# A change to a kernel

A Trainium2 kernel in Tile. Each change is traced through the code before it is run; then its result is given, and at the end why.

## The inputs

From the reference program:

~~~python
D_MODEL = 1024
BATCH = 1
SEQ = 256
DEPTH = 2
GRID_W = 64
CTX_LEN = 256
MIX_HALF = D_MODEL // 2
RET_HEADS = 4
RET_DV = MIX_HALF // RET_HEADS
RET_DK = RET_DV // 2
RET_DECAY_BASE = 5
GLA_HEADS = 4
GLA_DV = MIX_HALF // GLA_HEADS
GLA_DK = GLA_DV // 2
GLA_GATE_RANK = 16
GLA_GATE_TAU = 16.0
SCAN_CHUNK = 64
RET_QK = RET_HEADS * RET_DK
RET_V = RET_HEADS * RET_DV
GLA_QK = GLA_HEADS * GLA_DK
GLA_V = GLA_HEADS * GLA_DV
EVEN_SPLITS = (RET_QK, RET_QK, RET_V, RET_V, GLA_QK, GLA_QK, GLA_V, GLA_V, 2 * GLA_GATE_RANK)
EVEN_PROJ = 2 * RET_QK + 2 * RET_V + 2 * GLA_QK + 2 * GLA_V + 2 * GLA_GATE_RANK
ATT_HEAD_DIM = 64
ATT_Q_HEADS = D_MODEL // ATT_HEAD_DIM
ATT_GROUP = 4
ATT_KV_HEADS = ATT_Q_HEADS // ATT_GROUP
WINDOW = 128
ATT_BLOCK = 128
ATT_QW = ATT_Q_HEADS * ATT_HEAD_DIM
ATT_KVW = ATT_KV_HEADS * ATT_HEAD_DIM
ATT_PROJ = ATT_QW + 2 * ATT_KVW
ROPE_BASE = 10000.0
D_FF = 4 * D_MODEL
DEEPNORM_ALPHA = (2.0 * DEPTH) ** 0.25
LN_EPS = 1e-5
RMS_EPS = 1e-6
def setup_inputs(seed=0):
    out = dict(first_inputs(seed))
    for name, value in second_inputs(seed + 1).items():
        if name != "x":
            out[name + "_2"] = value
    return out
def setup_inputs(seed=0):
    import zlib
    import numpy as np
    out = dict(_drawn_inputs(seed))
    spreads = {}
    factors = {'ev_gla_gk_b': 8.0,
     'ev_gla_norm_g': 8.0,
     'od_sink': 8.0,
     'norm1_g_2': 4.004,
     'norm2_g_2': 7.382,
     'lb_logits_2': 7.178,
     'rec_out_g_2': 8.0,
     'q_norm_g_2': 8.0,
     'k_norm_g_2': 8.0,
     'idx_k_norm_g_2': 6.263,
     'idx_k_norm_b_2': 7.14,
     'attn_out_g_2': 8.0,
     'b_rg_2': 8.0,
     'b_re_2': 28.753}
    for name, (base, spread) in spreads.items():
        noise = np.random.default_rng([zlib.crc32(name.encode()), seed]).standard_normal(out[name].shape)
        drawn = base * np.exp(spread * noise) if base else spread * noise
        out[name] = __import__('jax').numpy.asarray(drawn.astype(out[name].dtype))
    for name, factor in factors.items():
        out[name] = (out[name] * factor).astype(out[name].dtype)
    return out
~~~

## The kernel

This version passes the check below. Parts that the changes do not touch are left out, as marked.

~~~python
import math
from contextlib import ExitStack
import numpy as np
import concourse.bass as bass
import concourse.tile as tile
from concourse import mybir
F32 = mybir.dt.float32
F32R = mybir.dt.float32r
BF = mybir.dt.bfloat16
I32 = mybir.dt.int32
AF = mybir.ActivationFunctionType
OP = mybir.AluOpType
# ... lines 13 to 18 left out
def shape_constants():
# ... lines 20 to 53 left out
    for h in (64, 32, 16, 8, 4, 2, 1):
        base = (i // (2 * h)) * 2 * h
        last = base + h - 1
        second = i > last
        a = i[:, None]
        m_ = np.where(second[None, :], (a > last[None, :]) & (a <= i[None, :]), (a > i[None, :]) & (a <= last[None, :]))
        lev.append(m_)
        msk.append((base[:, None] == base[None, :]) & ~second[:, None] & second[None, :])
    msk.append(np.eye(128))
# ... lines 63 to 80 left out
COFF = {}
# ... lines 82 to 88 left out
def emit(tc, I, out, taps=None, stop=None):
# ... lines 90 to 95 left out
    pe, ve, ac, po, sy = nc.tensor, nc.vector, nc.scalar, nc.gpsimd, nc.sync
    cp = st.enter_context(tc.tile_pool(name="const", bufs=1))
# ... lines 98 to 106 left out
    def pst(tag, shape=(128, 512)):
        return psum["pool"].tile(list(shape), F32, name=nm(tag + "_"), tag=tag, bufs=psum["tags"][tag])
# ... lines 109 to 120 left out
    def mt(tag, shape=(128, 512), dt=F32):
        return misc["pool"].tile(list(shape), dt, name=nm(tag + "_"), tag=tag, bufs=misc["tags"][tag])
# ... lines 123 to 135 left out
    def mmps(shape=(128, 512)):
        return pst("g", shape)
    def xps(shape=(128, 512)):
        return pst("x", shape)
# ... lines 140 to 165 left out
    def rsqrt(o, i, eps, scale=None):
        if scale is None:
            ve.tensor_scalar(o, i, eps, None, op0=OP.add)
        else:
            ve.tensor_scalar(o, i, scale, eps, op0=OP.mult, op1=OP.add)
# ... lines 171 to 204 left out
    class Opnd:
        def __init__(self, ntok, nk=8):
# ... lines 207 to 209 left out
            self.hi = [h4() for _ in range(g)]
            self.lo = [h4() for _ in range(g)]
# ... lines 212 to 217 left out
            g, j = divmod(k, self.per)
            return self._v(self.hi[g])[:, j:j + nk, c0:c1], self._v(self.lo[g])[:, j:j + nk, c0:c1]
        def __getitem__(self, k):
            return self.pair(k)
    def kview(w2d, k0, nk, c0, ncol):
        return w2d[k0 * 128:(k0 + nk) * 128, c0:c0 + ncol].rearrange("(k p) f -> p k f", p=128)
    def c128(c):
        return slice(c * 128, (c + 1) * 128)
    def mm3(ps, ah, al, bh, bl, start, stop):
        pe.matmul(ps, ah, bh, start=start, stop=False)
        pe.matmul(ps, ah, bl, start=False, stop=False)
        pe.matmul(ps, al, bh, start=False, stop=stop)
    def gemm_f(w2d, c0, ncol, aT, ntok, evac, pairs=False):
        nm_ = ncol // 128
        ps = [mmps((128, ntok)) for _ in range(nm_)]
        for half in range(2):
            w = wsplit(wload(kview(w2d, half * 4, 4, c0, ncol)), pairs)
            for m in range(nm_):
                ms = slice(m * 128, (m + 1) * 128)
                for k in range(4):
                    ah, al = aT[half * 4 + k]
                    mm3(ps[m], w[k][0][:, ms], w[k][1][:, ms], ah[:, :ntok], al[:, :ntok],
                        half == 0 and k == 0, half == 1 and k == 3)
                if half == 1:
                    evac(m, ps[m])
    def mm_t(ps, aT, tsl, k, w, start, stop, cs=slice(None)):
        ah, al = aT[k]
        pe.matmul(ps, ah[:, tsl], w[0][:, cs], start=start, stop=False)
        pe.matmul(ps, ah[:, tsl], w[1][:, cs], start=False, stop=False)
        pe.matmul(ps, al[:, tsl], w[0][:, cs], start=False, stop=stop)
    def gemm_t(w2d, c0, ncol, aT, toks, evac):
        ps = {t: mmps((128, ncol)) for t in toks}
        for half in range(2):
            w = wsplit(wload(kview(w2d, half * 4, 4, c0, ncol)))
            for t in toks:
                for k in range(4):
                    mm_t(ps[t], aT, c128(t), half * 4 + k, w[k], half == 0 and k == 0, half == 1 and k == 3)
                if half == 1:
                    evac(t, ps[t])
    crow = t1()[:24, :128]
    ac.dma_start(crow[0:8], I["c"].rearrange("b (k p) -> (b k) p", p=128))
    ac.dma_start(crow[8:16], I["c_ctx"].rearrange("(k p) -> k p", p=128))
    ac.dma_start(crow[16:24], I["c_2"].rearrange("b (k p) -> (b k) p", p=128))
    csil = t1()[:24, :128]
    act(csil, crow, AF.Silu)
    cps = xps((128, 24))
    pe.transpose(cps, csil, ident[:24, :24])
    cT1 = cp.tile([128, 8, 32], F32, name="cT1")
    cT2 = cp.tile([128, 8, 32], F32, name="cT2")
    po.memset(cT1, 0.0)
    po.memset(cT2, 0.0)
    ve.tensor_copy(cT1[:, :, 0], cps[:, 0:8])
    ve.tensor_copy(cT1[:, :, 1], cps[:, 8:16])
    ve.tensor_copy(cT2[:, :, 0], cps[:, 16:24])
    brA = cp.tile([96, 128], F32, name="brA")
    brB = cp.tile([48, 128], F32, name="brB")
    ac.dma_start(brA, I["b_mod"].rearrange("i (j p) -> (i j) p", p=128))
    ac.dma_start(brB, I["b_ada_2"].rearrange("i (j p) -> (i j) p", p=128))
# ... lines 276 to 285 stand in the diff
                      skip_group_check=True, tile_position=(0, 32 * a))
        for half in range(2):
            v = wload(kview(w2d, half * 4, 4, blk * 512, 512))
            for k in range(4):
                for a in range(4):
                    pe.matmul(ps[32 * a:32 * a + 32, :], cT[:, half * 4 + k, :], v[:, k, c128(a)], start=False,
                              stop=half == 1 and k == 3, skip_group_check=True, tile_position=(0, 32 * a))
# ... lines 293 to 311 stand in the diff
    for s, nme in enumerate(("x", "ctx")):
        for a in range(2):
            t_ = t4()
            ac.dma_start(t_, I[nme][0, a * 128:(a + 1) * 128, :])
            xin.append(t_)
    def affine_split(ps, dst, k, nk, c0, n, sc, bi):
        h = t2()
        hv = h[:, :nk * n].rearrange("p (a b) -> p a b", a=nk)
        for j in range(nk):
            act(hv[:, j], ps[:, j], AF.Identity, scale=sc[:, k + j:k + j + 1], bias=bi[:, k + j:k + j + 1])
        hi, lo = dst.span(k, nk, c0, c0 + n)
        split(hv, hi, lo, heng=ve)
    def transpose_in(srcs, dst, c0, sc, bi, ks=range(0, 8, 2)):
        for k in ks:
            ps = xps((128, 2, 256))
            for j in range(2):
                for a in range(2):
                    pe.transpose(ps[:, j, a * 128:(a + 1) * 128], srcs[a][:, (k + j) * 128:(k + j + 1) * 128], ident)
            affine_split(ps, dst, k, 2, c0, 256, sc, bi)
    W = I["ev_w_in"][0]
    TOK = (0, 1, 2, 3)
    vb = {}
    s1 = cp.tile([128, 2, 8], F32, name="s1_0")
    hT = Opnd(512)
    vps = {t: mmps() for t in TOK}
    for half in range(2):
        mods(0, half)
        mods(0, 2 + half)
        for r in (1, 0):
            ve.tensor_scalar_add(s1[:, r, 4 * half:4 * half + 4], cfm[0][:, r, 8 + 4 * half:12 + 4 * half], 1.0)
            transpose_in(xin[2 * r:2 * r + 2], hT, 256 * r, s1[:, r], vec(0, 0, r), ks=(4 * half, 4 * half + 2))
        w = wsplit(wload(kview(W, half * 4, 4, 2048, 512)))
        for t in TOK:
            for k in range(4):
                mm_t(vps[t], hT, c128(t), half * 4 + k, w[k], half == 0 and k == 0, half == 1 and k == 3)
    for t in TOK:
        if t % 2 == 0:
            big = t4()
        vb[t] = big[:, (t % 2) * 512:(t % 2) * 512 + 512]
        act(vb[t], vps[t], AF.Copy)
    if stop == "h":
        st.close()
        return
    cload_into(t4(), ["gla_f", "gla_b", "below"])
    th = cp.tile([128, 8], F32, name="th")
    ac.dma_start(th, bass.AP(tensor=I["ev_ret_theta"].tensor, offset=I["ev_ret_theta"].offset, ap=[[0, 128], [1, 8]]))
    lg = cp.tile([128, 8], F32, name="lg")
    ex, u, mk, num = sm((128, 8)), sm((128, 8)), sm((128, 8)), sm((128, 8))
    act(ex, th, AF.Exp)
    act(u, ex, AF.Identity, scale=-1.0, bias=one)
    act(lg, u, AF.Ln)
    ve.tensor_scalar(mk, u, 1.0, None, op0=OP.is_equal)
    ve.tensor_sub(num, lg, mk)
    ve.tensor_mul(num, num, ex)
    ve.tensor_scalar(u, u, -1.0, None, op0=OP.add)
    ve.tensor_sub(u, u, mk)
    ve.reciprocal(u, u)
    ve.scalar_tensor_tensor(lg, num, -1.0, u, op0=OP.mult, op1=OP.mult)
# ... lines 370 to 392 left out
    def ev_gate(i):
        def f(t, ps):
            g = e2()
            act(g, ps, AF.Tanh, scale=0.5)
            ve.scalar_tensor_tensor(g, g, 1.0, ps, op0=OP.add, op1=OP.mult)
# ... lines 398 to 400 left out
    def rms_head(o_ps):
# ... lines 402 to 406 left out
        ve.tensor_reduce(ss, sq.rearrange("p (a b) -> p a b", a=4), axis=AX.X, op=OP.add)
        rsqrt(ss, ss, 4e-6, 4.0 / 128)
        return o, ss
    def gate_head(o, ss, gi, gcol, grow, kchunk):
# ... lines 411 to 419 left out
        ps = xps()
# ... lines 421 to 425 left out
    def av_ps(A_x, A_c, v, head):
        o = xps((128, 4, 128))
        hs = slice(head * 128, (head + 1) * 128)
        for t in range(4):
            terms = []
            if t < 2:
                for sb in range(2):
                    terms.append((A_x[:, sb, t * 128:(t + 1) * 128], v[sb][:, hs]))
            for sb in range(2):
                terms.append((A_c[sb][:, t * 128:(t + 1) * 128], v[2 + sb][:, hs]))
# ... lines 436 to 445 left out
    ps = xps()
# ... lines 447 to 455 left out
    for t in range(4):
        zp = xps()
# ... lines 458 to 461 left out
        ve.tensor_scalar(mn, zp, 0.0, None, op0=OP.min)
        ve.scalar_tensor_tensor(nab, mn, 2.0, zp, op0=OP.mult, op1=OP.subtract)
# ... lines 464 to 466 left out
        la.append(mn)
    gemm_f(W, 1536, 512, hT, 512, ev_f(qb, kb, 0.125, 1.0))
    mods_rows(0, 4)
    mods_rows(0, 5)
# ... lines 471 to 474 left out
    for blk in range(2):
        q, k = qb[blk], kb[blk]
        V = []
        for d in range(2):
# ... lines 479 to 484 left out
            for c in (2, 3, 0, 1):
                ps = xps()
                pe.matmul(ps[:, :384], la[c][:, d * 256 + blk * 128:d * 256 + blk * 128 + 128], G, start=True, stop=True)
# ... lines 488 to 502 left out
            V.append((qI, kI, qL, kL, qX, kX))
        for hd in range(2):
            head = 2 * blk + hd
            pr = slice(64 * hd, 64 * hd + 64)
            (fqI, fkI, fqL, fkL, fqX, fkX), (bqI, bkI, bqL, bkL, bqX, bkX) = V
            pc = [xps(), xps()]
            px = xps((128, 2, 256))
            pb = xps((128, 4, 128))
# ... lines 511 to 534 left out
            heads.append(rms_head(o))
# ... lines 536 to 538 left out
    for blk in (6, 8):
        mods(0, blk)
    gemm_f(W, 0, 512, hT, 512, ev_f(qa, ka, 1.0, 0.125))
    for blk in (7, 9):
        mods(0, blk)
    gemm_t(W, 512, 512, hT, TOK, ev_t(va))
    mods_rows(0, 10)
    mods_rows(0, 11)
# ... lines 547 to 551 left out
    def ret_decay(head):
# ... lines 553 to 557 left out
        ve.scalar_tensor_tensor(DI, CT["rdm"], lb, DI, op0=OP.mult, op1=OP.add)
# ... lines 559 to 563 left out
    def ret_scores(head):
        blk, hd = divmod(head, 2)
# ... lines 566 to 570 left out
        for sb in range(2):
            pc = xps()
            pe.matmul(pc, ka[blk][pr, 256 + 128 * sb:384 + 128 * sb], qa[blk][pr, :], start=True, stop=True)
            ve.tensor_mul(Ac[sb][:, :256], pc[:, :256], DX[:, sb, :])
            ve.tensor_mul(Ac[sb][:, 256:], pc[:, 256:], DI[:, sb, :])
        px = xps((128, 2, 256))
        for sb in range(2):
            pe.matmul(px[:, sb, :], ka[blk][pr, 128 * sb:128 * sb + 128], qa[blk][pr, :256], start=True, stop=True)
        ve.tensor_mul(Ax, px, DI)
        att[head] = Ax, Ac
    ret_decay(0)
    ret_scores(0)
    ret_decay(1)
    for head in range(4):
        if head < 3:
            ret_scores(head + 1)
        if head < 2:
            ret_decay(head + 2)
        heads.append(rms_head(av_ps(*att[head], va, head)))
    for h_, (o, ss) in enumerate(heads):
        gate_head(o, ss, 0, h_ * 128, None, h_)
    for k in range(8):
        tap(f"yT{k}", yT[k][0].bitcast(F32))
        tap(f"yL{k}", yT[k][1].bitcast(F32))
    prow = t1()[:64, :128]
    ac.dma_start(prow[0:32], I["ln_g"].rearrange("i j (k p) -> (i j k) p", p=128))
    ac.dma_start(prow[32:64], I["ln_b"].rearrange("i j (k p) -> (i j k) p", p=128))
    ps = xps((128, 64))
    pe.transpose(ps, prow, ident[:64, :64])
    pcol = cp.tile([128, 2, 2, 2, 8], F32, name="pcol")
    ve.tensor_copy(pcol.rearrange("p g i j k -> p (g i j k)"), ps)
    def sc_bias(i, j, cs, cb, name, nrow=2):
        s_ = cp.tile([128, nrow, 8], F32, name=name + "s")
        b_ = cp.tile([128, nrow, 8], F32, name=name + "b")
        for r in range(nrow):
            ve.tensor_scalar_add(b_[:, r], cs[r], 1.0)
            ve.tensor_mul(s_[:, r], b_[:, r], pcol[:, 0, i, j])
            ve.tensor_mul(b_[:, r], b_[:, r], pcol[:, 1, i, j])
            ve.tensor_add(b_[:, r], b_[:, r], cb[r])
        return s_, b_
    s2, b2 = sc_bias(0, 0, [vec(0, 4, r) for r in range(2)], [vec(0, 3, r) for r in range(2)], "ln00")
    def brow1024(src_ap, eng=None):
        t_ = t4()
        (eng or po).dma_start(t_, bass.AP(tensor=src_ap.tensor, offset=src_ap.offset, ap=[[0, 128], [1, 1024]]))
        return t_
    def ln_stats(z, bs, hf):
        ve.bn_stats(bs[:, hf], z[:, hf * 512:(hf + 1) * 512])
    def ln_apply(z, bs):
        mv = sm((128, 4))
        ve.bn_aggr(mv[:, 0:2], bs)
        rsqrt(mv[:, 1:2], mv[:, 1:2], 1e-5)
        ve.tensor_scalar(mv[:, 2:3], mv[:, 0:1], mv[:, 1:2], -1.0, op0=OP.mult, op1=OP.mult)
        ve.tensor_scalar(z[:, 0:512], z[:, 0:512], mv[:, 0:1], mv[:, 1:2], op0=OP.subtract, op1=OP.mult)
        act(z[:, 512:1024], z[:, 512:1024], AF.Identity, scale=mv[:, 1:2], bias=mv[:, 2:3])
    def keep_x(z, rows, dst):
        xn = t4()
        po.tensor_tensor(xn, z, rows[0], op=OP.mult)
        po.tensor_tensor(xn, xn, rows[1], op=OP.add)
        po.dma_start(dst, xn)
    def tok_rows(d, t):
        return d[t * 128:(t + 1) * 128, :]
    def resid_half(ps, z, gate, cs, tmp):
# ... lines 633 to 638 stand in the diff
    g1 = [brow1024(mods_dram[0][r, 2048:3072]) for r in range(2)]
    lnr = [brow1024(I["ln_g"][0, 0]), brow1024(I["ln_b"][0, 0])]
    z, bst = {}, {}
    for t in (2, 3, 0, 1):
        z[t] = t4()
        po.dma_start(z[t], I["x" if t < 2 else "ctx"][0, (t % 2) * 128:(t % 2) * 128 + 128, :])
        bst[t] = sm((128, 2, 6))
    h2T = Opnd(512)
    ps = {t: mmps() for t in (2, 3, 0, 1)}
    for half in (1, 0):
        w = wsplit(wload(kview(Wo, half * 4, 4, 0, 512)))
        for t in (2, 3, 0, 1):
            for k in range(4):
                mm_t(ps[t], yT, c128(t), half * 4 + k, w[k], half == 1 and k == 0, half == 0 and k == 3)
    for t in (2, 3, 0, 1):
        resid_half(ps[t], z[t], g1[t // 2], HF[0], e2())
        ln_stats(z[t], bst[t], 0)
    w = {}
    for half in (1, 0):
        for k, x_ in enumerate(wsplit(wload(kview(Wo, half * 4, 4, 512, 512)))):
            w[half * 4 + k] = x_
    for r in (1, 0):
        for t in (2 * r, 2 * r + 1):
            ps = mmps()
            for j, k in enumerate((4, 5, 6, 7, 0, 1, 2, 3)):
                mm_t(ps, yT, c128(t), k, w[k], j == 0, j == 7)
# ... lines 665 to 670 stand in the diff
    for k in range(8):
        tap(f"h2h{k}", h2T[k][0].bitcast(F32))
        tap(f"h2l{k}", h2T[k][1].bitcast(F32))
# ... lines 674 to 688 stand in the diff
        ve.tensor_mul(s, r, r)
        hi, lo = hid[j]
        split(s, hi, lo)
    W1, W2 = I["mlp_w1"][0], I["mlp_w2"][0]
    acc = {}
    def w1_unit(c, u):
        return wsplit(wload(kview(W1, 0, 8, c * 512 + u * 256, 256)))
    def w1_mm(ps, w, m, sl):
        ms = slice(m * 128, (m + 1) * 128)
        for k in range(8):
            ah, al = h2T[k]
            mm3(ps[:, sl], w[k][0][:, ms], w[k][1][:, ms], ah[:, sl], al[:, sl], k == 0, k == 7)
    def w2_mm(w, hid, t):
        ps = mmps()
        for k in range(4):
            mm_t(ps, hid, c128(t), k, w[k], k == 0, k == 3)
        return ps
    hids = [Opnd(512, nk=4)]
    w = [w1_unit(0, u) for u in range(2)]
    ps = [mmps() for _ in range(4)]
    for sl in (slice(256, 512), slice(0, 256)):
        for j in range(4):
            w1_mm(ps[j], w[j // 2], j % 2, sl)
            if sl.start == 0:
                hidden(ps[j], hids[0], j, 512)
    for c in range(1, 9):
        if c < 8:
            hids.append(Opnd(512, nk=4))
        pw = []
        for u in range(2):
            if c < 8:
                w = w1_unit(c, u)
                for m in range(2):
# ... lines 722 to 728 stand in the diff
                continue
            for t in range(4):
                ps = w2_mm(w, hids[c - 1], t)
                if c == 1 and u == 0:
                    acc[t] = t4()
                if c == 1:
# ... lines 735 to 741 stand in the diff
            for t in (2, 3, 0, 1):
                r = t // 2
                for cs in HF:
                    xr = t2()
# ... lines 746 to 753 stand in the diff
    for r in (1, 0):
        for t in (2 * r, 2 * r + 1):
            bs = sm((128, 2, 6))
            for hf in range(2):
                ps = w2_mm(pw[hf], hids[7], t)
                tmp = e2()
                ve.tensor_mul(tmp, ps, g2[r][:, HF[hf]])
# ... lines 761 to 766 stand in the diff
    for k in range(8):
        tap(f"hh{k}", hT[k][0].bitcast(F32))
        tap(f"hl{k}", hT[k][1].bitcast(F32))
    if stop == "l0":
        st.close()
        return
    identb = cp.tile([128, 128], BF, name="identb")
    ve.tensor_copy(identb, ident)
    cload_into(t4(), ["cosk", "sink", "perm", "wm"])
    wmb = cp.tile([128, 2, 128], BF, name="wmb")
    ve.tensor_copy(wmb.rearrange("p a b -> p (a b)"), CT["wm"])
    sinkr = cp.tile([128, 16], F32, name="sinkr")
    po.dma_start(sinkr, bass.AP(tensor=I["od_sink"].tensor, offset=I["od_sink"].offset, ap=[[0, 128], [1, 16]]))
    nsink = cp.tile([128, 16], F32, name="nsink")
    for cb in range(2):
        ve.tensor_scalar(nsink[:, cb * 8:cb * 8 + 8].rearrange("p (m h) -> p m h", h=2),
                         sinkr[:, cb * 8:cb * 8 + 8].rearrange("p (h m) -> p m h", h=2), -1.0, None, op0=OP.mult)
    W = I["od_w_qkv"][0]
    def rope(raw, dst):
        ps = xps((128, 256))
        pe.matmul(ps, CT["perm"], raw, start=True, stop=True)
        tmp = t1()
        ve.tensor_mul(tmp, ps, CT["sink"])
        po.tensor_mul(dst, raw, CT["cosk"])
        ve.tensor_add(dst, dst, tmp)
    kT = t4()
    vT = t4()
    kraw = t4()
    kvw = sum([wsplit(wload(kview(W, half * 4, 4, 1024, 512))) for half in range(2)], [])
    for r in (1, 0):
        kps = [mmps((128, 256)) for _ in range(2)]
        for m in range(2):
            sl = slice(m * 128, (m + 1) * 128)
            for k in range(8):
                ah, al = hT[k]
                h, l = kvw[k]
                mm3(kps[m], h[:, sl], l[:, sl], ah[:, r * 256:r * 256 + 256], al[:, r * 256:r * 256 + 256],
                    k == 0, k == 7)
            if r:
                act(kT[:, m * 512 + 256:m * 512 + 512], kps[m], AF.Copy)
            else:
                act(kraw[:, m * 512:m * 512 + 256], kps[m], AF.Copy)
                rope(kraw[:, m * 512:m * 512 + 256], kT[:, m * 512:m * 512 + 256])
        for t in (2 * r, 2 * r + 1):
            ps = mmps((128, 256))
            sl = slice(t * 128, (t + 1) * 128)
            for k in range(8):
                mm_t(ps, hT, sl, k, kvw[k], k == 0, k == 7, cs=slice(256, 512))
            act(vT[:, t * 256:t * 256 + 256], ps, AF.Copy)
    kTh, kTl = h4(), h4()
    split(kT, kTh, kTl)
    qT = [(h4(), h4()) for _ in range(2)]
    for cb in range(2):
        def ev_q(m, ps, cb=cb):
            raw = t1()
            act(raw, ps, AF.Copy, scale=0.125)
            q = t1()
# ... lines 824 to 830 left out
    T_ = [dict() for _ in pairs]
# ... lines 832 to 871 left out
        cb, tq, m = pairs[i]
        o = T_[i]["o"] = pst("o", (128, 4, 128)) if m == 0 else T_[i - 1]["o"]
        with tc.high_priority(60):
            for c in range(4):
                for hd in range(2):
                    v0 = c * 256 + (2 * cb + hd) * 64
                    pe.matmul(o[64 * hd:64 * hd + 64, m, :], vT[:, v0:v0 + 64], T_[i]["pT"][:, c, hd], start=c == 0,
                              stop=c == 3, skip_group_check=True, tile_position=(0, 64 * hd))
        if m == 3:
            hi, lo = aT.span(cb * 4, 4, tq * 128, tq * 128 + 128)
            act(hi, o, AF.Copy)
            ve.tensor_sub(lo, o, hi.bitcast(F32))
    N_ = len(pairs)
    a_scores(0)
    a_max(0)
    for i in range(N_ + 1):
        if i + 1 < N_:
            a_scores(i + 1)
        if i < N_:
            a_exp(i)
        if i >= 1:
            a_evac(i - 1)
        if i + 1 < N_:
            a_max(i + 1)
        if i >= 1:
            a_av(i - 1)
        if i < N_:
            a_turn(i)
    psum_tags(g=4, x=4)
    tap("aT0", aT.hi[0].bitcast(F32))
    tap("aT1", aT.hi[1].bitcast(F32))
    W = I["od_w_out"][0]
    def od_out(cb, half):
        r = wr.tile([128, 2048], F32, name=nm("wr_"), tag="wr")
        v = r.rearrange("p (k f) -> p k f", k=4)
        for a in range(2):
            sy.dma_start(v[64 * a:64 * a + 64], bass.AP(
                tensor=W.tensor, offset=W.offset + (half * 512 + a * 256) * 1024 + cb * 512,
                ap=[[1024, 64], [64 * 1024, 4], [1, 512]]))
        return v
    g1 = brow1024(mods_dram[1][0, 2048:3072])
    lnr = [brow1024(I["ln_g"][1, 0]), brow1024(I["ln_b"][1, 0])]
    s2, b2 = sc_bias(1, 0, [vec(1, 4, 0)], [vec(1, 3, 0)], "ln10", nrow=1)
    z, bst = {}, {}
    for t in range(2):
        z[t] = t4()
        po.dma_start(z[t], tok_rows(xres1, t))
        bst[t] = sm((128, 2, 6))
    h2T = Opnd(256)
    xres2 = dp.tile([256, 1024], F32, name="xres2")
    for cb in range(2):
        w = sum([wsplit(od_out(cb, half)) for half in range(2)], [])
        for t in range(2):
            ps = mmps()
            for k in range(8):
                mm_t(ps, aT, c128(t), k, w[k], k == 0, k == 7)
            resid_half(ps, z[t], g1, HF[cb], e2())
            ln_stats(z[t], bst[t], cb)
# ... lines 930 to 935 stand in the diff
    W1, W2 = I["mlp_w1"][1], I["mlp_w2"][1]
    accp = {(t, hf): xps() for t in range(2) for hf in range(2)}
    hids = [None] * 8
    for c in range(9):
        pw = []
        for u in range(2):
            if c < 8:
                if u == 0:
                    hids[c] = Opnd(256, nk=4)
                w = w1_unit(c, u)
                for m in range(2):
                    ps = mmps((128, 256))
                    w1_mm(ps, w, m, slice(0, 256))
                    hidden(ps, hids[c], 2 * u + m, 256)
            if c:
                pw.append(wsplit(wload(kview(W2, (c - 1) * 4, 4, u * 512, 512))))
                if c == 8:
                    continue
                for t in range(2):
                    for k in range(4):
                        mm_t(accp[t, u], hids[c - 1], c128(t), k, pw[u][k], c == 1 and k == 0, False)
    for t in range(2):
        for hf in range(2):
            for k in range(4):
                mm_t(accp[t, hf], hids[7], c128(t), k, pw[hf][k], False, k == 3)
    n_row = t1()[:16, :128]
    ac.dma_start(n_row[0:8], I["norm1_g_2"].rearrange("i (k p) -> (i k) p", p=128))
    ac.dma_start(n_row[8:16], I["norm2_g_2"].rearrange("i (k p) -> (i k) p", p=128))
    ps = xps((128, 16))
    pe.transpose(ps, n_row, ident[:16, :16])
    ncol = cp.tile([128, 16], F32, name="ncol")
    ve.tensor_copy(ncol, ps)
    sB1 = cp.tile([128, 8], F32, name="sB1")
# ... lines 969 to 975 stand in the diff
    xs = []
    def rms_rows(x, sq_to):
        ss = sm((128, 1))
        act(sq_to, x, AF.Square, accum_out=ss)
        rsqrt(ss, ss, 1e-6, 1.0 / 1024)
        return ss
    for a in range(2):
        xr = t4()
        po.dma_start(xr, xres2[a * 128:(a + 1) * 128, :])
        zz = xr
        bs = sm((128, 2, 6))
        for hf in range(2):
            resid_half(accp[a, hf], zz, g2, HF[hf], e2())
            ln_stats(zz, bs, hf)
        ln_apply(zz, bs)
        po.tensor_mul(zz, zz, lnr[0])
        ve.tensor_add(zz, zz, lnr[1])
        x2.append(zz)
        w_ = t4()
# ... lines 995 to 1000 stand in the diff
    if stop == "l1":
        st.close()
        return
    misc_tags(t2=8, E=2, S=1, ro=2, md=10, t1=5)
    W = I["w_in_2"][0]
    lbr = [t2(), t2()]
    for r in range(2):
        ac.dma_start(lbr[r], bass.AP(tensor=I["lb_logits_2"].tensor, offset=I["lb_logits_2"].offset + r * 512,
                                     ap=[[0, 128], [1, 512]]))
    mxl = t2()
    ve.tensor_tensor(mxl, lbr[0], lbr[1], op=OP.max)
    for r in range(2):
        po.tensor_sub(lbr[r], lbr[r], mxl)
        act(lbr[r], lbr[r], AF.Exp)
    po.tensor_add(mxl, lbr[0], lbr[1])
    ve.reciprocal(mxl, mxl)
    po.tensor_mul(lbr[0], lbr[0], mxl)
    ve.tensor_scalar(lbr[1], lbr[0], -1.0, 1.0, op0=OP.mult, op1=OP.add)
    ft, kkt = [None] * 2, [None] * 2
    kF, qF, vv, iqT = t4(), t4(), t4(), t4()
    aqT, akT, av, rgs = t4(), t4(), t4(), t4()
    later = []
    def ev_rf(t, ps):
        sg = t2()
        act(sg, ps, AF.Sigmoid)
        po.tensor_mul(sg, sg, lbr[1])
        f = t2()
        ve.scalar_tensor_tensor(f, sg, 1.0e-19, lbr[0], op0=OP.max, op1=OP.add)
        ve.tensor_scalar(sg, f, -1.0, 1.0, op0=OP.mult, op1=OP.add)
        ft[t], kkt[t] = f, sg
    def ev_rq(m, ps):
        sg = t1()
        act(sg, ps, AF.Sigmoid)
        ve.tensor_mul(qF[:, m * 256:(m + 1) * 256], ps, sg)
    def ev_rg(t, ps):
        sg = t2()
        act(sg, ps, AF.Sigmoid)
        ve.tensor_mul(rgs[:, t * 512:(t + 1) * 512], ps, sg)
    def ev_to(dst):
        return lambda t, ps: act(dst[:, t * 512:(t + 1) * 512], ps, AF.Copy)
    def ev_iq(m, ps):
        act(iqT[:, m * 256:(m + 1) * 256], ps, AF.Copy, scale=0.125)
    def ev_qk(dst, cc):
        def f(t, ps):
            sq = t2()
            act(sq, ps, AF.Square)
            ss = sm((128, 8))
            ve.tensor_reduce(ss, sq.rearrange("p (h d) -> p h d", h=8), axis=AX.X, op=OP.add)
            rsqrt(ss, ss, 1e-6, 1.0 / 64)
            ve.tensor_tensor(sq.rearrange("p (h d) -> p h d", h=8), ps.rearrange("p (h d) -> p h d", h=8),
                             ss[:, :, None].to_broadcast([128, 8, 64]), op=OP.mult)
            def turn():
                p2 = xps((128, 4, 128))
                for m in range(4):
                    pe.transpose(p2[:, m], sq[:, m * 128:(m + 1) * 128], ident)
                act(dst.rearrange("p (m n) -> p m n", m=4)[:, :, t * 128:(t + 1) * 128], p2, AF.Copy,
                    scale=colp[:, cc:cc + 1])
            later.append(turn)
        return f
    PROJ = [("t", 512, ev_rf), ("f", 0, ev_rq), ("t", 1536, ev_rg), ("t", 1024, ev_to(vv)),
            ("f", 3584, ev_iq), ("t", 2048, ev_qk(aqT, 0)), ("t", 2560, ev_qk(akT, 1)), ("t", 3072, ev_to(av))]
    pw, pp = {}, {}
    def p_split(n):
        if n < 2 * len(PROJ):
            g, half = divmod(n, 2)
            kind, c0, _ = PROJ[g]
            src = kview(W, half * 4, 4, c0, 512) if kind == "t" else kview(W, 0, 8, c0 + half * 256, 256)
            pw[n] = wsplit(wload(src), lengs=(ve, po))
    def p_step(n):
# ... lines 1070 to 1072 left out
        w = pw.pop(n)
        if kind == "t":
            if half == 0:
                pp[g] = [mmps() for _ in range(2)]
# ... lines 1077 to 1081 left out
        else:
            for m in range(2):
                ps = mmps((128, 256))
# ... lines 1085 to 1109 left out
    ps = xps((128, 8))
# ... lines 1111 to 1120 left out
    ps = xps((72, 256))
# ... lines 1122 to 1128 left out
    for t in range(2):
        ps = xps((128, 72))
# ... lines 1131 to 1133 left out
        iws.append(iw)
# ... lines 1135 to 1141 left out
        def turn(t=t, n_=n_):
            ps2 = xps((128, 128))
            pe.transpose(ps2, n_, ident)
            act(ikT[:, t * 128:(t + 1) * 128], ps2, AF.Identity, scale=colp[:, 2:3], bias=colp[:, 3:4])
        later.append(turn)
    p_step(3)
    for t in range(2):
        ps = xps((128, 4, 128))
# ... lines 1150 to 1155 left out
    for t in range(2):
# ... lines 1157 to 1159 left out
        lft.append((hi, lo))
# ... lines 1161 to 1169 left out
    ps = xps((8, 384))
# ... lines 1171 to 1176 left out
    O = [mt("ro") for _ in range(2)]
    U = [dict() for _ in range(8)]
# ... lines 1179 to 1193 left out
    def h_scores(u):
        h, t = divmod(u, 2)
        D = U[u]
        ps = pst("s", (128, 8, 128))
# ... lines 1198 to 1203 left out
        ve.tensor_reduce(D["A"], Sm.rearrange("p l n -> p n l"), axis=AX.X, op=OP.add)
        if t == 1:
            px = xps((128, 128))
# ... lines 1207 to 1209 left out
    def h_out(u):
        h, t = divmod(u, 2)
        D = U[u]
        o = xps((128, 128))
# ... lines 1214 to 1221 left out
    def scores(tq):
# ... lines 1223 to 1227 left out
        for gi, grp in enumerate(groups):
            ps = xps((128, per, nk))
# ... lines 1230 to 1235 left out
            for j, hh in enumerate(grp):
                first = admt[:, 0:128] if tq == 0 else admt[:, 128:384]
                ve.scalar_tensor_tensor(sc, r[:, j], iws[tq][:, hh:hh + 1], first if gi == 0 and j == 0 else sc,
                                        op0=OP.mult, op1=OP.add)
# ... lines 1240 to 1280 left out
        ps = pst("t", (128, 4, 128))
# ... lines 1282 to 1288 left out
    def rec_out(t):
# ... lines 1290 to 1292 left out
        ve.tensor_reduce(ss, sq.rearrange("p (a b) -> p a b", a=4), axis=AX.X, op=OP.add)
# ... lines 1294 to 1299 left out
    T_ = [dict() for _ in pairs]
    den = {tq: sm((128, 8)) for tq in range(2)}
    oo = {}
    def d_scores(i):
# ... lines 1304 to 1306 left out
        for hd in range(2):
            s_ = pst("s", (128, nk))
            T_[i]["s"].append(s_)
# ... lines 1310 to 1345 left out
    def att_out(tq):
# ... lines 1347 to 1355 left out
        ve.tensor_reduce(ss, sq, axis=AX.X, op=OP.add)
# ... lines 1357 to 1364 left out
    def o_mm(half, t, cb):
        if half == 0:
            ops[t, cb] = mmps()
# ... lines 1368 to 1377 left out
    def router_in():
        po.memset(ones, 1.0)
        ve.tensor_tensor(wgs, wg, sB2[:, :, None].to_broadcast([128, 8, 20]), op=OP.mult)
        ps = pst("s", (128, 20))
# ... lines 1382 to 1402 left out
            router_in()
        if i in (1, 2):
            ow_split(0, i - 1)
        if i in (4, 5, 6):
            o_mm(0, 1 - (i - 4) // 2, i % 2)
        if i == 5:
            att_out(1)
        if i in (5, 6):
            ow_split(1, i - 5)
    x3 = x2
    def x3_add(t, cb):
        cs = HF[cb]
        tmp = t2()
        ve.tensor_mul(tmp, ops[t, cb], g1[:, cs])
        ve.tensor_add(x3[t][:, cs], x3[t][:, cs], tmp)
    att_out(0)
    for t in (1, 0):
        for cb in range(2):
            if (t, cb) not in ops:
                o_mm(0, t, cb)
            o_mm(1, t, cb)
            x3_add(t, cb)
    tap("x3", x3[0])
    if stop == "mix":
        st.close()
        return
    def logits_in(t):
        ss = sm((128, 4))
        w_ = t4()
        for hf in range(2):
            act(w_[:, HF[hf]], x3[t][:, HF[hf]], AF.Square, accum_out=ss[:, hf:hf + 1])
        ve.tensor_tensor(ss[:, 2:3], ss[:, 0:1], ss[:, 1:2], op=OP.add)
        rsqrt(ss[:, 2:3], ss[:, 2:3], 1e-6, 1.0 / 1024)
        ve.tensor_scalar(w_[:, HF[0]], x3[t][:, HF[0]], ss[:, 2:3], None, op0=OP.mult)
        act(w_[:, HF[1]], x3[t][:, HF[1]], AF.Copy, scale=ss[:, 2:3])
        for g in range(2):
            ps = pst("s", (128, 4, 128))
            for j in range(4):
                pe.transpose(ps[:, j], w_[:, c128(4 * g + j)], ident)
            if g:
                ve.tensor_copy(hmT[:, 4 * g:4 * g + 4, c128(t)], ps)
            else:
                act(hmT[:, 4 * g:4 * g + 4, c128(t)], ps, AF.Copy)
        lps[t] = pst("t" if t else "o", (128, 20))
        for k in range(8):
            pe.matmul(lps[t], hmT[:, k, c128(t)], wgs[:, k], start=k == 0, stop=k == 7)
        hi, lo = h4(), h4()
        split(w_, hi, lo)
        po.dma_start(xs_dram[t * 128:(t + 1) * 128, :], w_)
        return hi, lo
    hmT_ = [t4() for _ in range(2)]
    class HmT:
        def __getitem__(self, ix):
            p, k, c = ix
            if isinstance(k, slice):
                return hmT_[k.start // 4].rearrange("p (k n) -> p k n", k=4)[p, :, c]
            return hmT_[k // 4].rearrange("p (k n) -> p k n", k=4)[p, k % 4, c]
# ... lines 1460 to 1465 stand in the diff
    R_ = t2(F32, (128, 400))
    off = 0
    def rv(*shape):
        nonlocal off
        n = int(np.prod(shape))
        v = R_[:, off:off + n]
        off += n
        if len(shape) == 2:
            v = v.rearrange("p (a b) -> p a b", a=shape[0])
        elif len(shape) == 3:
            v = v.rearrange("p (a b c) -> p a b c", a=shape[0], b=shape[1])
        return v
    tie = CT["tie"][:, 0:8].rearrange("p (a b) -> p a b", a=2)
    lgt = rv(2, 20)
    for t in (1, 0):
        ve.tensor_tensor(lgt[:, t], lps[t], brt, op=OP.add)
    gm, g_oh, tm2 = rv(2, 1), rv(2, 4), rv(2, 1)
    def first_max(src, oh, mx):
        ve.tensor_reduce(mx, src, axis=AX.X, op=OP.max)
        ve.tensor_tensor(oh, src, mx.to_broadcast([128, 2, 4]), op=OP.is_equal)
        ve.tensor_tensor(oh, oh, tie, op=OP.mult)
        ve.tensor_reduce(tm2, oh, axis=AX.X, op=OP.max)
        ve.tensor_tensor(oh, oh, tm2.to_broadcast([128, 2, 4]), op=OP.is_equal)
    gl = lgt[:, :, 0:4]
    first_max(gl, g_oh, gm)
    psum_tags(g=4, x=4)
    ps = xps((128, 3, 4))
    pe.matmul(ps[:, 0], CT["lt"], g_oh[:, 0], start=True, stop=True, skip_group_check=True)
    pe.matmul(ps[:, 1], CT["lt"], g_oh[:, 1], start=True, stop=False, skip_group_check=True)
    pe.matmul(ps[:, 1], ones, g_oh[:, 0], start=False, stop=True, skip_group_check=True)
    pe.matmul(ps[:, 2], ones, g_oh[:, 0], start=True, stop=False, skip_group_check=True)
    pe.matmul(ps[:, 2], ones, g_oh[:, 1], start=False, stop=True, skip_group_check=True)
    rk4, rank = rv(2, 4), rv(2, 1)
    ve.tensor_tensor(rk4, ps[:, 0:2], g_oh, op=OP.mult)
    ve.tensor_reduce(rank, rk4, axis=AX.X, op=OP.add)
    Gr = h4()
    Gv = Gr.rearrange("p (t g s) -> p t g s", t=2, g=4)
    for g in range(4):
        for t in range(2):
            ve.tensor_scalar(Gv[:, t, g], CT["slot"], rank[:, t], g_oh[:, t, g:g + 1], op0=OP.is_equal, op1=OP.mult)
    xg = Opnd(512)
    def gather(k):
        ps = xps()
        for part in range(2):
            for t in range(2):
                pe.matmul(ps, xhl[t][part][:, c128(k)], Gr[:, HF[t]], start=part == 0 and t == 0, stop=part == 1 and t == 1)
        a = t2()
        act(a, ps, AF.Identity, scale=sB2[:, k:k + 1], bias=bB2[:, k:k + 1])
        split(a, *xg[k], heng=None if k % 2 else ve)
    for k in range(2):
        gather(k)
    eg, gate = rv(2, 4), rv(2, 1)
    ve.tensor_tensor(eg, gl, gm.to_broadcast([128, 2, 4]), op=OP.subtract)
    act(eg, eg, AF.Exp)
    ve.tensor_reduce(gate, eg, axis=AX.X, op=OP.add)
    em, ein = rv(2, 4, 4), rv(2, 4)
    ve.tensor_tensor(em, lgt[:, :, 4:20].rearrange("p t (g e) -> p t e g", g=4),
                     g_oh[:, :, None, :].to_broadcast([128, 2, 4, 4]), op=OP.mult)
    ve.tensor_reduce(ein, em, axis=AX.X, op=OP.add)
    oh1, oh2, m1, m2, en2 = rv(2, 4), rv(2, 4), rv(2, 1), rv(2, 1), rv(2, 4)
    first_max(ein, oh1, m1)
    ve.scalar_tensor_tensor(en2, oh1, -3.0e38, ein, op0=OP.mult, op1=OP.add)
    first_max(en2, oh2, m2)
    ew, w1_, w2_, comb = rv(2, 1), rv(2, 1), rv(2, 1), rv(2, 4)
    ve.tensor_tensor(ew, m2, m1, op=OP.subtract)
    act(ew, ew, AF.Exp)
    ve.scalar_tensor_tensor(w1_, ew, 1.0, gate, op0=OP.add, op1=OP.mult)
    ve.reciprocal(w1_, w1_)
    ve.tensor_tensor(w2_, w1_, ew, op=OP.mult)
    ve.tensor_tensor(comb, oh1, w1_.to_broadcast([128, 2, 4]), op=OP.mult)
    ve.tensor_tensor(oh2, oh2, w2_.to_broadcast([128, 2, 4]), op=OP.mult)
    ve.tensor_tensor(comb, comb, oh2, op=OP.add)
# ... lines 1538 to 1543 left out
    ve.tensor_scalar(ovm[:, 1:2], ovm[:, 0:1], -1.0, 4.0, op0=OP.mult, op1=OP.add)
# ... lines 1545 to 1548 left out
    ps = xps((128, 4, 4))
# ... lines 1550 to 1554 left out
    def scatter_in():
        for t in range(2):
            ps = xps((128, 4, 128))
# ... lines 1558 to 1562 left out
    def experts(steps, last):
        yp = [None, None]
        def w_part(Wd, xop, sl):
            p = mmps()
# ... lines 1567 to 1571 left out
        def turn(he):
            ps = xps((128, 4, 128))
# ... lines 1574 to 1580 left out
        def down(step, hh, hl_, end):
            wsrc, _, _, _, gts, e = step
            if e == 0:
                yp[:] = [xps(), xps()]
# ... lines 1585 to 1601 left out
            for hf in range(2):
                for t in range(2):
                    ps = xps()
# ... lines 1605 to 1607 left out
                    if end:
                        last(t, HF[hf])
        prev = None
        for step in steps:
            wsrc, xop, sl, cb, _, e = step
# ... lines 1613 to 1630 left out
    with tc.If(ovn > 0):
        rk2 = sm((128, 2))
        ve.tensor_scalar(rk2, rank.rearrange("p a b -> p (a b)"), -128.0, None, op0=OP.add)
        sl_ = t1()[:, :128]
        o_, _ = COFF["slot"]
# ... lines 1636 to 1642 left out
        ps = xps((128, 256))
# ... lines 1644 to 1647 left out
        ps = xps((128, 4))
# ... lines 1649 to 1653 left out
        for t in range(2):
# ... lines 1655 to 1658 left out
            parts.append((hi, lo))
        for k in range(8):
            ps = xps((128, 128))
# ... lines 1662 to 1666 left out
            act(a, ps, AF.Identity, scale=sB2[:, k:k + 1], bias=bB2[:, k:k + 1])
# ... lines 1668 to 1679 left out
    data = dict(inputs)
# ... lines 1681 to 1690 left out
~~~

## The check

Each version is built for the chip and then run in the instruction-level simulator with its race detector on. The run must end, and the outputs must be finite and agree with the reference within bounds. A version can fail by a data race, a semaphore race, a deadlock, NaN or inf, wrong values, a read of memory that it has not written, or a refusal by the build. The simulator fills memory that was never written with NaN and refuses most reads of bytes that still belong to an earlier tile. Tile gives a tile its slot at its first write; tiles of one tag take their slots in the order in which the code first writes them, while other ready work may be reordered; a deadlock over slots is found when the kernel is built. The race detector takes semaphore waits and drains, with what follows from them, as order. Queue order serves between TensorE's matmuls and transposes, except in the row-tile case below; on another engine it does not order a compute instruction's write after an earlier compute instruction's read, whatever the distance. It also counts as data races, when nothing orders them, two engines on one PSUM bank and 32-partition quadrant, reads included; two matmuls from different row tiles of one tiling mode into one bank and quadrant; and two Pool instructions in which different Q7 cores both read or both write the same 16 partitions, the cores being counted from each operand's start partition. A wait on an engine's compute instruction covers its earlier compute instructions. Most reads of SBUF or PSUM bytes last written under another tensor's name are refused, padding included.

## Change 1, to the kernel above

~~~diff
--- before.py
+++ after.py
@@ -276,10 +276,10 @@
     MOD = [(I["w_mod"][0], cT1, brA, 0, 2), (I["w_mod"][1], cT1, brA, 48, 2), (I["w_ada_2"][0], cT2, brB, 0, 1)]
     cfm = [cp.tile([128, n, 48], F32, name=f"cfm{i}") for i, (_, _, _, _, n) in enumerate(MOD)]
     mods_dram = [dp.tile([n, 6144], F32, name=f"mods{i}") for i, n in enumerate((2, 1, 1))]
-    def mods_ev(i, blk):
+    def mods_ev(i, blk, ps_of=xps):
         w2d, cT, br, j0, _ = MOD[i]
         nb = br.shape[0]
-        ps = xps((128, 128))
+        ps = ps_of((128, 128))
         for a in range(4):
             j = j0 + blk * 4 + a
             pe.matmul(ps[32 * a:32 * a + 32, :], ident[:nb, j:j + 1].to_broadcast([nb, 32]), br, start=True, stop=False,
@@ -293,19 +293,18 @@
         ev = md()
         act(ev, ps, AF.Copy)
         return ev
-    def mods_col(i, blk, ev):
-        p2 = xps((128, 128))
+    def mods_col(i, blk, ev, ps_of=xps):
+        p2 = ps_of((128, 128))
         pe.transpose(p2, ev, ident)
         n = MOD[i][4]
         ve.tensor_copy(cfm[i][:, :, blk * 4:blk * 4 + 4], p2.rearrange("p (a r) -> p r a", r=32)[:, :n])
     def mods(i, blk):
         mods_col(i, blk, mods_ev(i, blk))
-    def mods_rows(i, blk, col=False):
-        ev = mods_ev(i, blk)
-        if col:
-            mods_col(i, blk, ev)
+    def rows_out(i, blk, ev):
         for r in range(2 if i == 0 else 1):
             po.dma_start(mods_dram[i][r, blk * 512:(blk + 1) * 512].rearrange("(a f) -> a f", a=4), ev[r:r + 97:32, :])
+    def mods_rows(i, blk):
+        rows_out(i, blk, mods_ev(i, blk))
     def vec(i, v, r):
         return cfm[i][:, r, v * 8:v * 8 + 8]
     xin = []
@@ -633,6 +632,22 @@
         ve.tensor_mul(tmp, ps, gate[:, cs])
         ve.scalar_tensor_tensor(z[:, cs], z[:, cs], ALPHA, tmp, op0=OP.mult, op1=OP.add)
     HF = (slice(0, 512), slice(512, 1024))
+    NF = (3, (1, 2, 3, 4, 5, 6), 1, 2, 2)
+    fills = [(1, 0), (1, 2), (1, 1), (1, 3), (1, 4), (1, 5), (1, 6), (1, 8), (1, 7), (1, 9), (2, 0), (2, 2), (2, 1), (2, 3),
+             (2, 4), (1, 10), (1, 11), (2, 5), (2, 6), (2, 8), (2, 7), (2, 9), (2, 10), (2, 11)]
+    turns = []
+    def fill(n=1, ps_of=mmps, last=False):
+        for _ in range(n):
+            i, b = fills.pop(0)
+            ev = mods_ev(i, b, ps_of)
+            if turns:
+                mods_col(*turns.pop(), ps_of)
+            if b in (4, 5, 10, 11):
+                rows_out(i, b, ev)
+            else:
+                turns.append((i, b, ev))
+        if last and turns:
+            mods_col(*turns.pop(), ps_of)
     xcres = dp.tile([256, 1024], F32, name="xcres")
     xres = dp.tile([256, 1024], F32, name="xres")
     Wo = I["ev_w_out"][0]
@@ -665,6 +680,8 @@
             resid_half(ps, z[t], g1[r], HF[1], e2())
             ln_stats(z[t], bst[t], 1)
             ln_apply(z[t], bst[t])
+        if r == 0:
+            fill(NF[0])
         transpose_in([z[2 * r], z[2 * r + 1]], h2T, 256 * r, s2[:, r], b2[:, r])
         for a in range(2):
             keep_x(z[2 * r + a], lnr, tok_rows(xcres if r else xres, a))
@@ -674,15 +691,6 @@
     if stop == "l0a":
         st.close()
         return
-    fills = [lambda b=b: mods(1, b) for b in (0, 2, 1, 3, 6, 8, 7, 9)]
-    fills += [lambda b=b: mods_rows(1, b) for b in (4, 5, 10, 11)]
-    fills += [lambda b=b: mods(2, b) for b in (0, 2, 1, 3)]
-    fills += [lambda b=b: mods_rows(2, b) for b in (4, 5)]
-    fills += [lambda b=b: mods_rows(2, b, True) for b in (6, 8, 7, 9)]
-    fills += [lambda b=b: mods_rows(2, b) for b in (10, 11)]
-    def fill():
-        if fills:
-            fills.pop(0)()
     def hidden(ps, hid, j, n):
         r, s = e2()[:, :n], e2()[:, :n]
         act(r, ps, AF.Relu)
@@ -722,7 +730,8 @@
                     ps = mmps()
                     w1_mm(ps, w, m, slice(0, 512))
                     hidden(ps, hids[c], 2 * u + m, 512)
-                fill()
+                if c in NF[1]:
+                    fill()
             w = wsplit(wload(kview(W2, (c - 1) * 4, 4, u * 512, 512)))
             if c == 8:
                 pw.append(w)
@@ -735,7 +744,6 @@
                     act(acc[t][:, HF[u]], ps, AF.Copy)
                 else:
                     ve.tensor_add(acc[t][:, HF[u]], ps, acc[t][:, HF[u]])
-            fill()
         if c == 7:
             lnr = [brow1024(I["ln_g"][0, 1]), brow1024(I["ln_b"][0, 1])]
             g2 = [brow1024(mods_dram[0][r, 5120:6144]) for r in range(2)]
@@ -746,8 +754,6 @@
                     po.dma_start(xr, tok_rows(xcres if r else xres, t % 2)[:, cs])
                     po.tensor_tensor(acc[t][:, cs], acc[t][:, cs], g2[r][:, cs], op=OP.mult)
                     ve.scalar_tensor_tensor(acc[t][:, cs], xr, ALPHA, acc[t][:, cs], op0=OP.mult, op1=OP.add)
-    while fills:
-        fill()
     s1_1, b1_1 = sc_bias(0, 1, [vec(1, 1, r) for r in range(2)], [vec(1, 0, r) for r in range(2)], "ln01")
     xres1 = dp.tile([256, 1024], F32, name="xres1")
     hT = Opnd(512)
@@ -761,6 +767,8 @@
                 ve.tensor_add(acc[t][:, HF[hf]], acc[t][:, HF[hf]], tmp)
                 ln_stats(acc[t], bs, hf)
             ln_apply(acc[t], bs)
+        if r == 0:
+            fill(NF[2], last=True)
         transpose_in([acc[2 * r], acc[2 * r + 1]], hT, 256 * r, s1_1[:, r], b1_1[:, r])
     for a in range(2):
         keep_x(acc[a], lnr, tok_rows(xres1, a))
@@ -930,6 +938,7 @@
             if cb == 1:
                 tap(f"z1_{t}", z[t])
                 ln_apply(z[t], bst[t])
+    fill(NF[3])
     transpose_in([z[0], z[1]], h2T, 0, s2[:, 0], b2[:, 0])
     for a in range(2):
         keep_x(z[a], lnr, tok_rows(xres2, a))
@@ -969,7 +978,6 @@
     sB2 = cp.tile([128, 8], F32, name="sB2")
     bB1, bB2 = vec(2, 0, 0), vec(2, 3, 0)
     ve.scalar_tensor_tensor(sB1, vec(2, 1, 0), 1.0, ncol[:, 0:8], op0=OP.add, op1=OP.mult)
-    ve.scalar_tensor_tensor(sB2, vec(2, 4, 0), 1.0, ncol[:, 8:16], op0=OP.add, op1=OP.mult)
     g2 = brow1024(mods_dram[1][0, 5120:6144])
     lnr = [brow1024(I["ln_g"][1, 1]), brow1024(I["ln_b"][1, 1])]
     x2 = []
@@ -995,6 +1003,8 @@
         ss = rms_rows(zz, w_)
         ve.tensor_scalar(w_, zz, ss, None, op0=OP.mult)
         xs.append(w_)
+    fill(len(fills) - NF[4], last=True)
+    ve.scalar_tensor_tensor(sB2, vec(2, 4, 0), 1.0, ncol[:, 8:16], op0=OP.add, op1=OP.mult)
     tap("x2", x2[0])
     hB = Opnd(256)
     transpose_in(xs, hB, 0, sB1, bB1)
@@ -1460,6 +1470,7 @@
     hmT = HmT()
     xs_dram = dp.tile([256, 1024], F32, name="xs_dram")
     xhl, lps = [None, None], [None, None]
+    fill(NF[4], last=True)
     for t in (1, 0):
         xhl[t] = logits_in(t)
     misc_tags(t2=9, t1=6)
~~~

### Trace

1. The hunks, in order.
- `mods_ev` and `mods_col` gain `ps_of=xps`, which selects PSUM tag "x" or "g". Tile shape stays (128,128).
- `mods_rows` loses `col` and is built on the new `rows_out`.
- `NF`, `fills` (24 pairs), `turns` and `fill(n, ps_of, last)` are defined after `HF`. The old lambda list goes.
- Calls: `fill(NF[0])` before the r=0 `transpose_in` into `h2T`; `fill()` under `c in NF[1]` in the first MLP; the second per-unit call and the `while fills` drain go.
- `fill(NF[2], last=True)` comes before the r=0 `transpose_in` into `hT`, and `fill(NF[3])` before the layer-1 `transpose_in` into `h2T`.
- `fill(len(fills) - NF[4], last=True)` precedes the moved `sB2`. `fill(NF[4], last=True)` precedes `logits_in`.

2. Counts. `NF[0]`=3 pops indices 0-2: (1,0),(1,2),(1,1). The MLP loop runs c=1..8, and the call stands under `if c < 8`. For c=1..6 with u=0,1 that is 12 pops, indices 3-14: (1,3),(1,4),(1,5),(1,6),(1,8),(1,7),(1,9),(2,0),(2,2),(2,1),(2,3),(2,4). c=7 pops none. `NF[2]`=1 pops (1,10). `NF[3]`=2 pops (1,11),(2,5). Six remain, so `6 - 2` pops (2,6),(2,8),(2,7),(2,9). The last call pops (2,10),(2,11). 3+12+1+2+4+2 = 24, so no pop hits an empty list.

3. The delayed turn. The first trip evaluates (1,0): `turns` is empty and the triple is appended. The second evaluates (1,2), then `mods_col(*turns.pop(), ps_of)` writes block 0, then (1,2) is appended. Middle trip (1,4): block 3 of model 1 is turned, and b=4 goes to `rows_out`, leaving `turns` empty. At (2,4) the pending (2,3) is turned. In the four-item call (2,6),(2,8),(2,7) are turned by their successors, and `last and turns` turns (2,9). In the calls `NF[2]` and `NF[3]` only row blocks occur with nothing pending. No `ev` is therefore left pending across attention or across `misc_tags(... md=10 ...)`.

4. Are column reads still after their writes? `vec(i,v)` covers blocks 2v and 2v+1.
- `s1_1` reads vec(1,1) and vec(1,0), blocks 0-3; block 3 is turned at (1,4), c=1, u=1, before it.
- `sc_bias(1, 0, ...)` reads vec(1,4) and vec(1,3), blocks 6-9; (1,9) is turned when (2,0) is filled.
- `sB1` reads vec(2,1), blocks 2-3, and `bB1` is blocks 0-1; all are turned by (2,4).
- `sB2` reads vec(2,4), blocks 8-9, completed by the four-item call. Its old place would have read unwritten columns; the move puts it just after that call. `bB2` is only a view, and its first printed use is in `gather`.
- The first printed use of `sB2` is `router_in`, later than the move.
No column is read early.

5. Row reads. `g1 = brow1024(mods_dram[1][0, 2048:3072])` needs blocks 4 and 5, written at c=1,u=1 and c=2,u=0. `g2 = brow1024(mods_dram[1][0, 5120:6144])` needs blocks 10 and 11; (1,11) is written in `fill(NF[3])`, before the layer-1 MLP and so before this read. Model 2 blocks 4 and 5 are written by then too, before the mixer whose `x3_add` uses its gate. Bytes 5120:6144 of `mods_dram[2]` are now written only before `logits_in`; the line that reads them is not printed, so nothing can be shown against it.

6. A dropped write: previously `mods_rows(2, b, True)` for b in 6,8,7,9 wrote both columns and DRAM rows 3072:5120; now only columns are written. Does anything read those rows? Every printed use of that shift and scale is by column: `wgs` with `sB2`, and `gather` and the overflow path with `scale=sB2[:, k:k + 1], bias=bB2[:, k:k + 1]`. `xs_dram` receives the unmodulated `w_`. No printed line reads the dropped rows; left-out lines cannot be judged.

7. PSUM tags and slots. The fills use "g". Could a fill wait for a bank whose release lies after it?
- First MLP: the four-wide `ps` list of c=0 is released by `hidden`, and each `mmps()` at c≥1 is read by `hidden` or by the accumulation into `acc`, none of which waits on a fill.
- r=0 after `w2_mm`: each `ps` is read by `ve.tensor_mul(tmp, ps, ...)` before the fill.
- Layer 1 end: `accp` holds all four "x" banks until `resid_half`. A fill on "x" would queue there, but `mmps` keeps off it. The `xps((128, 16))` for `n_row` waits for `accp` release, and `resid_half` does not need `ncol`, so there is no cycle.
- Before `logits_in`: `o_mm` uses `mmps()` in the same span, so "g" exists, and every `ops` tile has been consumed by `x3_add`.
A fill itself holds one "g" bank for `mods_ev` (released by `act(ev, ps, AF.Copy)`) and then one for the transpose (released by the copy to `cfm`).

8. The "md" ring. `mods_ev` writes a new `ev` before the pending one is transposed, so two slots must be live. One slot would cycle: the new copy would wait for the old `ev`, whose transpose is written after it and needs only PE. Correction: that transpose does not depend on the new copy, but a ring of one still gets its slots in first-write order, and the old `ev` is released by its own transpose, which can be ready; the only trouble would be a build that takes instructions strictly in code order. In layer 2 the printed count is md=10. The counts before it, and whether layer 1's misc tags contain "md", are in left-out lines; that decides two calls and cannot be settled here.

9. Legality and races. The matmuls are unchanged: tiles at `(0, 32 * a)` are column tiles of one row tile, each in its own 32-partition quadrant. The PSUM page of the Trainium skill makes the zero region the bank times the quadrants written, so each of the four `start=True` matmuls clears only its own group's bits. The pending transpose goes to a separate PSUM tile, so it does not share a bank with an open group. `pe.transpose(p2, ev, ident)` is full 128×128 float32. The reads of `p2` and `ps` are by VectorE and ScalarE, as PSUM requires, and no GpSimd operand lies in PSUM.

10. DRAM order: `rows_out` and `brow1024` meet on `mods_dram` tiles from pool `dp`, so the dependence is tracked, and writer precedes reader in code. On DMA order the Trainium skill requires the completion semaphore, which Tile emits for a tracked read after write.

11. Weight buffers: each fill calls `wload` twice without `wsplit`; the raw tile is freed by the fill's own matmuls. At the fill in the `acc` stage `pw` holds split tiles, and fills need none of those. `wload` is also used by the projections of layer 2, so the buffer exists at the late calls. No new allocation enlarges SBUF.

12. Weighing. Counts close at 24, every printed column and row read follows its write, and no bank cycle appears. The riskiest new access is `sB2` reading vec(2,4), closed by `last=True` in the call just above it. What remains is unprinted: the "md" tag in layer 1 and the late reader of `mods_dram[2]`. Neither is shown to fail, so the forecast is a pass.

Verdict before the run: it passes the check (chance of passing: 77 in 100).

### Result

The version passed the check.

## Why change 1 passed

A near version read memory that it had not written, or went out of bounds:

~~~text
RuntimeError: Attempt to read data for sbuf tensor cfm2_110 (id: 19) accessed memory that's uninitialized
~~~

From that version to this one:

~~~diff
--- before.py
+++ after.py
@@ -633,5 +633,5 @@
         ve.scalar_tensor_tensor(z[:, cs], z[:, cs], ALPHA, tmp, op0=OP.mult, op1=OP.add)
     HF = (slice(0, 512), slice(512, 1024))
-    NF = (3, (1, 1.5, 2, 3, 4, 5, 6, 7), 1, 2, 2)
+    NF = (3, (1, 2, 3, 4, 5, 6), 1, 2, 2)
     fills = [(1, 0), (1, 2), (1, 1), (1, 3), (1, 4), (1, 5), (1, 6), (1, 8), (1, 7), (1, 9), (2, 0), (2, 2), (2, 1), (2, 3),
              (2, 4), (1, 10), (1, 11), (2, 5), (2, 6), (2, 8), (2, 7), (2, 9), (2, 10), (2, 11)]
@@ -979,5 +979,4 @@
     bB1, bB2 = vec(2, 0, 0), vec(2, 3, 0)
     ve.scalar_tensor_tensor(sB1, vec(2, 1, 0), 1.0, ncol[:, 0:8], op0=OP.add, op1=OP.mult)
-    ve.scalar_tensor_tensor(sB2, vec(2, 4, 0), 1.0, ncol[:, 8:16], op0=OP.add, op1=OP.mult)
     g2 = brow1024(mods_dram[1][0, 5120:6144])
     lnr = [brow1024(I["ln_g"][1, 1]), brow1024(I["ln_b"][1, 1])]
@@ -1006,4 +1005,5 @@
         xs.append(w_)
     fill(len(fills) - NF[4], last=True)
+    ve.scalar_tensor_tensor(sB2, vec(2, 4, 0), 1.0, ncol[:, 8:16], op0=OP.add, op1=OP.mult)
     tap("x2", x2[0])
     hB = Opnd(256)
~~~

`sB2` was the most exposed consumer of the delayed turns. It reads `vec(2, 4, 0)`, columns 32 to 39 of `cfm[2]`, written by blocks 8 and 9.

A column block is written when the next fill turns it, or by `last=True`. In this version 3+12+1+2 pops come first. `fill(len(fills) - NF[4], last=True)` then pops (2,6), (2,8), (2,7), (2,9), and `last` turns (2,9). The `sB2` line follows that call, so all eight columns exist.

The near version's loop makes 14 pops, its value `1.5` matching no `c`. Its next three pops reach (2,8), which is still pending in `turns`; (2,9) is not yet evaluated. Its `sB2` line stood before the fill call that completes blocks 8 and 9, and the message names uninitialized `cfm2_110`, consistent with that read.

The new `NF` alone would not help: at the old place (2,8) would not even be popped (not run). Moving the line is what cures it.

The rule is that a VectorE read of an SBUF tile needs an earlier write in code of the columns it reads, and it comes from the code and the message. The kernel before the change kept the old place safe: its first MLP makes 28 `fill()` calls for 24 fills, each column block turned at once, so all are done before layer 1 and `while fills:` finds none left.

On a chip. No chip run of this version is shown, and a pass in the simulator leaves that open.

The trace in hindsight. The forecast was right. Step 4 decided it: the move of `sB2` behind the four-item call, with the old place reading unwritten columns, which the near run shows under its own `NF`. Recounted, 3+12+1+2+4+2 = 24 and every block lands where steps 2 to 5 put it. Two statements slip without touching the verdict: the "Bytes 5120:6144" of step 5 are float32 columns, not bytes, and the opening claim of step 8, that two slots must be live, is withdrawn by its own correction. Step 8 rested on left-out "md" counts, and steps 5 and 6 on unprinted readers of `mods_dram[2]`. The pass settles those doubts for the simulator.

To carry over. When work is spread into fill calls that finish one call late, list for each consumer the last block it reads and check that its delayed turn, not only its pop, precedes the consumer in code.
